# A change to a kernel

A Trainium2 kernel in raw Bass. Each change is traced through the code before it is run; then its result is given, and at the end why.

## The inputs

From the reference program:

~~~python
D_MODEL = 1024
BATCH = 1
SEQ = 256
DEPTH = 1
HGRN_EXPAND = 128
HGRN_WIDTH = D_MODEL
HGRN_HEADS = HGRN_WIDTH // HGRN_EXPAND
HGRN_HEAD_V = HGRN_WIDTH // HGRN_HEADS
HGRN_CHUNK = 16
POOL_WINDOWS = (2, 4, 8, 16)
POOL_GROUPS = len(POOL_WINDOWS)
POOL_WIDTH = D_MODEL
POOL_GROUP_DIM = POOL_WIDTH // POOL_GROUPS
D_FF = 4 * D_MODEL
IN_COLS = 4 * HGRN_WIDTH + POOL_WIDTH + 2 * D_MODEL
DEEPNORM_ALPHA = (2.0 * DEPTH) ** 0.25
DEEPNORM_BETA = (8.0 * DEPTH) ** -0.25
LN_EPS = 1e-5
RMS_EPS = 1e-6
N_MEM = 256
EPS = 1e-6
NEG = -1e30
ROPE_THETA = 10000.0
MOBA_HEADS = 8
MOBA_HD = 64
MOBA_WIDTH = MOBA_HEADS * MOBA_HD
MOBA_BLOCK = 256
MOBA_TOPK = 3
Q_CHUNK = 128
GMLP_GROUPS = 8
GMLP_GD = 64
GMLP_WIDTH = GMLP_GROUPS * GMLP_GD
GMLP_CHUNK = 128
N_BRANCH = 2
IN_COLS_2 = 3 * MOBA_WIDTH + 2 * GMLP_WIDTH + N_BRANCH * D_MODEL
XA_HEADS = 4
XA_HD = 128
XA_WIDTH = XA_HEADS * XA_HD
PEER_HEADS = 8
PEER_NKEYS = 128
PEER_N = PEER_NKEYS * PEER_NKEYS
PEER_DQ = 256
def setup_inputs(seed=0):
    out = dict(first_inputs(seed))
    for name, value in second_inputs(seed + 1).items():
        if name != "x":
            out[name + "_2"] = value
    return out
def setup_inputs(seed=0):
    import zlib
    import numpy as np
    out = dict(_drawn_inputs(seed))
    spreads = {}
    factors = {'lb_logits': 3.216,
     'hgrn_norm_g': 3.805,
     'norm_mix_g_2': 4.353,
     'gmlp_norm_g_2': 6.915,
     'norm_xa_g_2': 8.0,
     'norm_mem_g_2': 8.0,
     'norm_ffn_g_2': 27.84,
     'final_g_2': 31.91}
    for name, (base, spread) in spreads.items():
        noise = np.random.default_rng([zlib.crc32(name.encode()), seed]).standard_normal(out[name].shape)
        drawn = base * np.exp(spread * noise) if base else spread * noise
        out[name] = __import__('jax').numpy.asarray(drawn.astype(out[name].dtype))
    for name, factor in factors.items():
        out[name] = (out[name] * factor).astype(out[name].dtype)
    return out
~~~

## The kernel

This version passes the check below. Parts that the changes do not touch are left out, as marked.

~~~python
from contextlib import ExitStack
import numpy as np
import concourse.bass as bass
import concourse.mybir as mybir
P = 128
T = 256
MT = T // P
D = 1024
DC = D // P
HEADS = 8
CH = 16
NCH = T // CH
# ... lines 13 to 28 left out
STAGES = [
# ... lines 30 to 32 left out
    ("ga2", 4, 4), ("gb2", 4, 4), ("ma", 2, 4), ("gm", 2, 4), ("wo2", 4, 0), ("xq", 2, 2),
    ("xo", 2, 0), ("pq", 8, 16),
# ... lines 35 to 39 left out
    _b, _r = _b + _nb, _r + _ng
NBLOCKS = _b
WIDE, WBLOCKS = {}, {}
_w = 0
for _n, _k in [("i", 2), ("wo", 2), ("down", 8), ("wo2", 2), ("xo", 1)]:
    WIDE[_n], WBLOCKS[_n] = _w, _k
    _w += 4
def half_end(b, h=1):
    return 2 * b + h + 1
def group_end(stage, j):
    nb, ng = GROUPS[stage]
    if ng < nb:
        return half_end(BLOCK[stage] + (nb // ng) * (j + 1) - 1)
    per = ng // nb
    return half_end(BLOCK[stage] + j // per, 1 if per == 1 else (j % per) * 2 // per)
SPLIT, _k = {}, 0
for _n, _p in [("x", 2), ("pooled", 4), ("o", 4), ("m", 4), ("mem", 4), ("ln1", 4), ("h", 16),
               ("h2", 4), ("at", 2), ("gm", 2), ("m2", 4), ("h3", 4), ("ax", 2), ("h4", 4)]:
    SPLIT[_n] = _k
    _k += _p
AUX = {}
_a = 0
for _n, _k in [("kT", 4), ("sc", 4), ("sx", 4), ("U", 2 * NPAIR - 2), ("osum", 1), ("obc", 4), ("memT", 4), ("ln1T", 4),
               ("h2T", 4), ("pv0", 1), ("pv1", 1), ("z", 2), ("h3Ta", 2), ("qTa", 1),
               ("h3Tb", 1), ("xpva", 1), ("h3Tc", 1), ("qTb", 1), ("h4Ta", 2), ("psa", 1), ("xpvb", 1), ("psb", 2), ("h4Tb", 2), ("psc", 13)]:
    AUX[_n] = _a
    _a += _k
VEC = {n: 8 * i for i, n in enumerate(
    ["lb0", "lb1", "hg", "ps", "ln1g", "ln1b", "mixg", "memg"])}
NVEC = 8 * len(VEC)
CON, _c = {}, 0
for _n, _k in [("ident", 128), ("ones", 128), ("amask", 384), ("cmask", 128), ("xmask", 128), ("cos", 256),
               ("sin", 256), ("invc", 64), ("reset", 256), ("iota", 16),
               ("zero", 1)]:
    CON[_n] = (_c, _k)
# ... lines 75 to 111 left out
def build(nc, weights, vecs, consts, xT, x, mem, rows, gws, gbs, subkeys, experts, out):
    ctx = ExitStack()
    with ctx:
        BASE = 16512
        SMALL = 16224
        UB = 8192
        at = [BASE]
        def small(name, shape, dt=F32):
            size = int(np.prod(shape[1:])) * 4
            t = nc.alloc_sbuf_tensor_at(name, shape, dt, offset=at[0])
            at[0] += (size + 31) // 32 * 32
            assert at[0] <= BASE + SMALL, (name, at[0] - BASE)
# ... lines 124 to 155 left out
        S = unit("S", 21, [P, 2, HEADS, P])
# ... lines 157 to 195 left out
        QX = unit("QX", 17, [P, XH, T])
        QN = unit("QN", 18, [P, MT, XH * XHD])
        XS = unit("XS", 19, [P, MT, XH, T])
        XT = unit("XT", 20, [P, XH, 2, T])
        AXo = pair("AXo", 12, 4, 12, 4096)
        H4 = unit("H4", 10, [P, DC, T])
        PQW = {j: unit(f"PQW{j}", u, [P, DC, 256])
               for j, u in ((2, 14), (3, 15), (4, 7), (5, 4), (6, 9), (7, 13))}
        QP = unit("QP", 20, [P, 2, T], off=6144)
        SK = unit("SK", 16, [P, 16, NK])
        SC = unit("SC", 17, [P, MT, 16, NK])
        PQ0 = BLOCK["pq"]
        XO_END = half_end(PQ0 - 1)
        VALUES_END = "values"
# ... lines 210 to 216 stand in the diff
        for n in range(16 * TOPK):
            before_ = None if n in OPENED else _free.pop(0)
            u = OPENED[n][0] if n in OPENED else UNIT_OF[before_]
            _uses[u] = _uses.get(u, 0) + 1
            UNIT_OF.append(u)
            USED_BY.append(before_)
            NTH.append(_uses[u])
            if u != 18:
                _free.append(n)
        R = {u: unit(f"R{u}", u, [P, 2 * D]) for u in sorted(_uses)}
        eq0 = unit("eq0", 17, [P, 2, 16, 16], off=4096)
        DIAG = unit("DIAG", 19, [P, TOPK, P])
        JUNK = unit("JUNK", 20, [P, D])
        YO = unit("YO", 17, [P, MT, D])
# ... lines 231 to 249 left out
        cand = small("cand", [P, 16, 16])
        eq = unit("eq", 20, [P, 2, 16, 16], off=4096)
        tv = small("tv", [P, 2, 16])
        ti = small("ti", [P, 2, 16], U32)
        tif = small("tif", [P, 2, 16])
        cv = small("cv", [P, 16])
        cp = small("cp", [P, 2, 16], U32)
        cpf = small("cpf", [P, 2, 16])
        ef = small("ef", [P, 2, 16])
        gx = small("gx", [P, 16])
        gs = small("gs", [P, 2])
        psum = ctx.enter_context(nc.psum_tensor("ps", [P, 8, 512], F32))
        def bank(r):
            return psum[:, r % 2, :]
        def aux(a):
            return psum[:, 2 + a % 2, :]
        TURNED = ("ln1T", "h2T")
        def norm_turn(m, q):
            return ("h3Ta", q) if m == 0 else (("h3Tb", "h3Tc")[q], 0)
        def aux_bank(name, j):
            if name == "h4Ta":
                return psum[:, 4 + j, :]
            return psum[:, 2 + j, :] if name in TURNED and j >= 2 else aux(AUX[name] + j)
        def scores_of(j, m):
            i = QUERIES.index((j, m))
            return ("psa", 0) if i == 0 else ("psb", i - 1) if i < 3 else ("psc", i - 3)
        def wait_query(eng, j, m):
            if m:
                eng.wait_ge(gemm_done, half_end(PQ0 + j))
            else:
                eng.wait_ge(half_done, 5 + j)
            return bank(RING["pq"] + QUERIES.index((j, m)))[:, 0:T]
        raw_ready = [sem(f"raw_ready{s}") for s in range(4)]
        hi_ready, lo_ready = sem("hi_ready"), sem("lo_ready")
        split_hi, split_lo = sem("split_hi"), sem("split_lo")
# ... lines 285 to 339 left out
        def has_hi(eng, name, j):
            eng.wait_ge(split_hi, SPLIT[name] + j + 1)
        def has_lo(eng, name, j):
            eng.wait_ge(split_lo, SPLIT[name] + j + 1)
# ... lines 344 to 364 left out
        def _(sp):
# ... lines 366 to 392 left out
            load(BLOCK["xq"] + 1, (BLOCK["xq"] + 1) % 4, half_end(BLOCK["wo2"] + 1))
# ... lines 394 to 396 left out
            for j in range(2):
                load(BLOCK["xo"] + j, (BLOCK["xo"] + j) % 4, half_end(BLOCK["wo2"] + 2 + j))
# ... lines 399 to 411 left out
        def _(pe):
# ... lines 413 to 439 left out
            def halves_of(kind, dst, s, op, ready, need=None, first=True, last=True, k0=0, mid=None):
                for h in range(2):
# ... lines 442 to 444 left out
                    if need:
                        has_lo(pe, *need[h])
# ... lines 447 to 452 left out
            def query(j, m, hs=(0, 1)):
                i, b = QUERIES.index((j, m)), PQ0 + j
                r = RING["pq"] + i
                w = raw[b % 4] if j < 2 else PQW[j]
                for h in hs:
                    if h == 0:
                        free_bank(r)
                        pe.wait_ge(*((raw_ready[b % 4], 16 * (b // 4 + 1)) if j < 2 else (pq_in[j], 16)))
                    if j == 0:
                        wait_aux(pe, ("h4Ta", "h4Tb")[m], h)
                    for c in range(2):
                        for k in range(4 * h, 4 * h + 4):
                            mm = pe.matmul(bank(r)[:, c * P:(c + 1) * P], w[:, k, c * P:(c + 1) * P],
                                           H4[:, k, m * P:(m + 1) * P], start=(c == 0 and k == 0),
                                           stop=(k == 7), skip_group_check=True)
                    if m:
                        mm.then_inc(gemm_done, 1)
                    elif h:
                        mm.then_inc(half_done, 1)
            def head_scores(j, m):
                i = QUERIES.index((j, m))
                wait_drained(pe, "pq", i)
                if i == 0:
                    pe.wait_ge(sk_in, 16)
                dst = free_aux(*scores_of(j, m))
                for c in range(2):
                    mm = pe.matmul(dst[:, c * P:(c + 1) * P], QP[:, c, m * P:(m + 1) * P],
                                   SK[:, 2 * j + c, :], start=True, stop=True)
                mm.then_inc(aux_done, 1)
            def wide_groups(stage, op, name=None, mid=None):
                for g in range(2):
                    if mid and g == 1:
                        mid()
                    for k in range(WBLOCKS[stage]):
                        b = BLOCK[stage] + WBLOCKS[stage] * g + k
                        for h in range(2):
                            w = take(b % 4, half_end(b, h))
                            if name and g == 0:
                                has_lo(pe, name, 2 * k + h)
# ... lines 492 to 503 left out
            def halves(stage, j, op, kind, need=None):
                b = BLOCK[stage] + j
                for h in range(2):
                    r = RING[stage] + 2 * j + h
                    w = take(b % 4, half_end(b, h))
                    if need and h == 0:
                        has_lo(pe, need, 1)
                    free_bank(r)
                    kind(bank(r), w, op, range(4 * h, 4 * h + 4), k0=-4 * h).then_inc(gemm_done, 1)
            def free_aux(name, j=0):
                a = AUX[name] + j
                if name == "h4Ta":
                    wait_wide(pe, "xo", 1 + j)
# ... lines 517 to 624 left out
            def pool_groups(h):
                b = BLOCK["pool"]
                w = take(b % 4, half_end(b, h))
                for g in (2 * h, 2 * h + 1):
                    has_lo(pe, "pooled", g)
# ... lines 630 to 654 left out
            has_lo(pe, "mem", 3)
# ... lines 656 to 676 left out
            one("q2", 0, opC, across, first_of("h2"))
# ... lines 678 to 750 left out
            for j in range(2):
                halves("ma", j, AT, across, "at")
            for j in range(2):
                halves("gm", j, GM, across, "gm")
# ... lines 755 to 773 left out
            def both_sides(stage, op, name):
                nk = WBLOCKS[stage]
                for k in range(nk):
                    b = BLOCK[stage] + k
                    for h in range(2):
                        w = take(b % 4, half_end(b, h))
                        has_lo(pe, name, 2 * k + h)
# ... lines 781 to 787 left out
                                                   skip_group_check=True)
                        mm.then_inc(gemm_done, 1)
            def turn_side(name, j, m, q, n_gain):
                dst = free_aux(name, j)
                pe.wait_ge(xn_gain, n_gain)
                for n in range(4):
                    mm = pe.transpose(dst[:, n * P:(n + 1) * P],
                                      XN[:, m, (4 * q + n) * P:(4 * q + n + 1) * P], ident)
                mm.then_inc(aux_done, 1)
            def cross_query(m, pieces):
                r = RING["xq"] + m
                for k, h in pieces:
                    b = BLOCK["xq"] + k
                    if (k, h) == (0, 0):
                        free_bank(r)
                    w = take(b % 4, half_end(b, h))
                    has_lo(pe, "h3", 2 * m + k)
                    for i in (2 * h, 2 * h + 1):
                        for n, (a, o) in enumerate(parts(w, opB)):
                            mm = pe.matmul(bank(r), o[:, 4 * k + i, m * P:(m + 1) * P],
                                           a[:, 2 * i:2 * i + 2, :].rearrange("p a b -> p (a b)"),
                                           start=(k == 0 and i == 0 and n == 0),
                                           stop=(k == 1 and i == 3 and n == 2), skip_group_check=True)
                    if m:
                        mm.then_inc(gemm_done, 1)
                    elif (k, h) == (1, 1):
                        mm.then_inc(half_done, 1)
            def query_turn(m):
                wait_drained(pe, "xq", m)
                transposes(("qTa", "qTb")[m], 0, [QN[:, m, h * P:(h + 1) * P] for h in range(XH)])
            def cross_scores(m, n):
                wait_wide(pe, "wo2", 3 + m)
                wait_drained(pe, ("xka", "xkb")[n], 0)
# ... lines 821 to 842 left out
            both_sides("wo2", opC, "m2")
            side_half("wo2", opC, 1, 0, 0, 0)
            side_half("wo2", opC, 1, 0, 0, 1)
            turn_side("h3Ta", 0, 0, 0, 1)
            side_half("wo2", opC, 1, 0, 1, 0)
            side_half("wo2", opC, 1, 0, 1, 1)
            cross_query(0, [(0, 0), (0, 1)])
            turn_side("h3Ta", 1, 0, 1, 2)
            side_half("wo2", opC, 1, 1, 0, 0)
            cross_query(0, [(1, 0), (1, 1)])
            side_half("wo2", opC, 1, 1, 0, 1)
            query_turn(0)
            side_half("wo2", opC, 1, 1, 1, 0)
            cross_scores(0, 0)
            cross_scores(0, 1)
            side_half("wo2", opC, 1, 1, 1, 1)
            turn_side("h3Tb", 0, 1, 0, 3)
            cross_turn(0, 0)
            cross_turn(0, 1)
            cross_query(1, [(0, 0)])
            cross_values(0)
            turn_side("h3Tc", 0, 1, 1, 4)
            cross_query(1, [(0, 1), (1, 0), (1, 1)])
            has_lo(pe, "ax", 0)
            side("xo", AXo, 0, 0)
            query_turn(1)
            side("xo", AXo, 1, 0)
            turn_side("h4Ta", 0, 0, 0, 5)
            cross_scores(1, 0)
            cross_scores(1, 1)
            turn_side("h4Ta", 1, 0, 1, 6)
            query(0, 0)
            head_scores(0, 0)
            cross_turn(1, 0)
            cross_turn(1, 1)
            query(1, 0, (0,))
            cross_values(1)
            query(1, 0, (1,))
            head_scores(1, 0)
            has_lo(pe, "ax", 1)
# ... lines 883 to 892 stand in the diff
                for k in range(*PICKS[it][g]):
                    rows_ = wait_row(pe, it, k)
                    for n in range(2):
                        mm = pe.matmul(psum[:, 4 + 2 * m + n, :], DIAG[:, k, :],
                                       rows_[:, D + n * 512:D + (n + 1) * 512],
                                       start=(it % 8 == 0 and k == 0), stop=True,
# ... lines 899 to 914 stand in the diff
            for it in range(1, 6):
                one_, two_ = QUERIES[2 * it + 4:2 * it + 6]
                for g in range(8):
                    sums(it, g)
                    if g in (0, 1):
                        query(*one_, (g,))
                    if g == 3:
                        head_scores(*one_)
                    if g in (3, 4):
                        query(*two_, (g - 3,))
                    if g == 6:
                        head_scores(*two_)
            for it in range(6, 15):
                for g in range(8):
                    sums(it, g)
            for g in range(len(PICKS[15]) - 1):
                sums(15, g)
        @block.scalar
        def _(act):
# ... lines 934 to 947 left out
            def upper_half(b, h):
                split_to[0] = b
                upper(b % 4, 16 * (b // 4 + 1), halves_=(h,))
# ... lines 951 to 970 left out
            act.activation(lbd[:, :], lbd[:, :], ACT.Exp).then_inc(lb_exp, 1)
# ... lines 972 to 979 left out
            act.activation(EG[:, :, :], G[:, :, :], ACT.Exp).then_inc(eg_ready, 1)
            act.activation(KI[:, :, :], G[:, :, :], ACT.Exp, scale=-1.0).then_inc(ki_exp, 1)
# ... lines 982 to 984 left out
            act.activation(KE[:, :, :], KE[:, :, :], ACT.Exp).then_inc(ke_exp, 1)
# ... lines 986 to 1001 left out
            for st_, dst in (("og", OG), ("ga", GA), ("gb", GB)):
# ... lines 1003 to 1005 left out
                for j in range(4):
# ... lines 1007 to 1009 left out
                    if (st_, j) == ("gb", 2):
                        act.wait_ge(o_var, 1)
                        act.activation(st16[:, :], st16[:, :], ACT.Sqrt).then_inc(o_std, 1)
                        has_lo(act, "pooled", 3)
# ... lines 1014 to 1027 left out
            act.activation(mrs[:, :], mrs[:, :], ACT.Sqrt).then_inc(mem_sd, 1)
# ... lines 1029 to 1038 left out
            act.activation(rst[:, :], rst[:, :], ACT.Sqrt).then_inc(ln_std, 1)
# ... lines 1040 to 1064 left out
            act.activation(rst[:, :], rst[:, :], ACT.Sqrt).then_inc(ln_std, 1)
            def warm(func):
                st.then(act.activation(lbd[:, 2:3], C("zero"), func))
            def root(n):
                act.wait_ge(rms_ms, n)
                act.activation(rst[:, :], rst[:, :], ACT.Sqrt).then_inc(rms_sd, 1)
# ... lines 1071 to 1099 left out
            def exps(a):
                act.wait_ge(att_max, a + 1)
                for h in range(4):
                    for m in range(MT):
                        sl = slice(0, P) if m == 0 else slice(P, 3 * P)
                        ins = act.activation(AS[:, h, sl], AS[:, h, sl], ACT.Exp,
# ... lines 1106 to 1113 left out
            warm(ACT.Exp)
# ... lines 1115 to 1130 left out
            act.activation(ssq[:, :, 2], ssq[:, :, 2], ACT.Sqrt).then_inc(gv_sd, 1)
# ... lines 1132 to 1143 left out
            ahead(BLOCK["gm"] + 1)
            for j in range(4):
                act.wait_ge(m2_ready, j + 1)
                hi_of(j, AM[:, j], opC)
                if j:
                    ahead(BLOCK["wo2"] + j - 1)
# ... lines 1150 to 1152 left out
            ahead(BLOCK["wo2"] + 3)
            act.wait_ge(gemm_done, half_end(BLOCK["gm"] + 1))
            act.dma_start(SK[:, :, :], subkeys).then_inc(sk_in, 16)
            xq, xo = BLOCK["xq"], BLOCK["xo"]
            def square_side(stage, n, m, g):
                wait_wide(act, stage, n)
                ins = act.activation(XS[:, m].rearrange("p h t -> p (h t)")[:, 512 * g:512 * g + 512],
                                     XR[:, m, 512 * g:512 * g + 512], ACT.Square, scale=float(D) ** -0.5,
                                     accum_out=ssq[:, m, g:g + 1])
                if g:
                    ins.then_inc(xn_sq, 1)
                else:
                    st.do(ins)
            def root_side(turn, m):
                act.wait_ge(xn_ms, turn)
                act.activation(rst[:, m:m + 1], rst[:, m:m + 1], ACT.Sqrt).then_inc(xn_sd, 1)
            def hi_side(m, q):
                act.activation(opB[0][:, 4 * q:4 * q + 4, m * P:(m + 1) * P],
                               v3(batch(act, *norm_turn(m, q)), 4), ACT.Copy).then_inc(split_hi, 1)
            def cross_rows(m):
                if m:
                    act.wait_ge(gemm_done, half_end(xq + 1))
                else:
                    act.wait_ge(half_done, 2)
                act.wait_ge(xn_r, 1 + m)
                drain(act.activation(QN[:, m, :], bank(RING["xq"] + m), ACT.Copy, scale=rst[:, m:m + 1]),
                      "xq", m)
# ... lines 1180 to 1182 left out
            def cross_exps(m, n):
                act.wait_ge(att_max, 3 + 2 * m + n)
                for h in range(2):
                    i = 4 * m + 2 * n + h
                    ins = act.activation(XS[:, m, 2 * n + h, :], psum[:, 4 + 2 * m + n, h * T:(h + 1) * T],
                                         ACT.Exp, bias=amx[:, i:i + 1], scale=float(XHD) ** -0.5,
                                         accum_out=asm[:, i:i + 1])
                    if h == 0:
                        st.do(ins)
                ins.then_inc(att_exp, 1)
            def cross_turned(m, n):
                act.wait_ge(quad_done, 7 + 4 * m + n)
                act.activation(XT[:, 2 * n:2 * n + 2, :, m * P:(m + 1) * P],
                               psum[:, 4 + 2 * m + n, :].rearrange("p (h s t) -> p h s t", h=2, s=2),
                               ACT.Copy).then_inc(xt_second if n else att_t, 1)
            def values_hi(m):
                act.activation(AXo[0][:, :, m * P:(m + 1) * P], v3(batch(act, ("xpva", "xpvb")[m]), 4),
                               ACT.Copy).then_inc(split_hi, 1)
            def rows_across(name, m):
                drain_aux(act.activation(H4[:, 0:4, m * P:(m + 1) * P], v3(batch(act, name, 0), 4),
                                         ACT.Copy), name, 0)
            warm(ACT.Sqrt)
# ... lines 1205 to 1216 stand in the diff
            cross_exps(0, 0)
            cross_exps(0, 1)
# ... lines 1219 to 1244 stand in the diff
                drain_aux(act.activation(SC[:, m, 2 * j:2 * j + 2, :], v3(batch(act, *name)[:, 0:T], 2),
                                         ACT.Copy, scale=rst[:, m:m + 1]), *name)
            def gate_exp(it):
                act.wait_ge(top_v, it + 1)
                act.activation(gx[:, :], cv[:, :], ACT.Exp, bias=gs[:, 0:1],
                               accum_out=gs[:, 1:2]).then_inc(top_e, 1)
            def activate(it, g):
                par, (k0, k1) = it % 2, PICKS[it][g]
                act.wait_ge(dot_done, it * TOPK + k1)
                act.activation(act_d[:, par, k0:k1], dots[:, par, k0:k1], ACT.Gelu_apprx_tanh,
                               scale=rst[:, it // 8:it // 8 + 1]).then_inc(gelu_done, 1)
                if it == 15 and k0 == TOPK - 1:
                    return
                act.wait_ge(coef_ready, 8 * it + g + 1)
                if it > 0:
                    act.wait_ge(up_done, (it - 1) * TOPK + k1)
                for k in range(k0, k1):
                    ins = act.activation(DIAG[:, k, :], ident, ACT.Copy, scale=coef[:, par, k:k + 1])
                ins.then_inc(dg_ready, 1)
            def queries(j, m):
                drain(act.activation(QP[:, :, m * P:(m + 1) * P], v3(wait_query(act, j, m), 2), ACT.Copy),
                      "pq", QUERIES.index((j, m)))
            queries(0, 0)
            head_scores(0, 0)
            cross_turned(1, 0)
            cross_turned(1, 1)
            values_hi(1)
# ... lines 1272 to 1294 stand in the diff
            gate_exp(2)
            head_scores(1, 1)
            activate(0, 7)
            def square(m, part, cs):
                return act.activation(YO[:, m, cs], XR[:, m, cs], ACT.Square, scale=float(D) ** -0.5,
                                      accum_out=ssq[:, m, part:part + 1])
            def last_root(m):
                act.wait_ge(fin_ms, m + 1)
                act.activation(rst[:, m:m + 1], rst[:, m:m + 1], ACT.Sqrt).then_inc(fin_sd, 1)
            for it in range(1, 15):
                one_, two_ = QUERIES[2 * it + 4:2 * it + 6] if it < 6 else (None, None)
                for g in range(8):
                    activate(it, g)
                    if one_ and g == 2:
                        queries(*one_)
                    if one_ and g == 3:
                        head_scores(*one_)
                    if two_ and g == 5:
                        queries(*two_)
                    if two_ and g == 6:
                        head_scores(*two_)
                    if it < 14 and g == 4:
                        gate_exp(it + 2)
# ... lines 1318 to 1322 left out
            for g in range(len(PICKS[15])):
                activate(15, g)
            warm(ACT.Sqrt)
# ... lines 1326 to 1335 left out
        def _(dve):
# ... lines 1337 to 1339 left out
            def lower(j, src, op, name):
                has_hi(dve, name, j)
# ... lines 1342 to 1348 left out
            def lo_turned(name, batch_, j, op, gain=None):
# ... lines 1350 to 1352 left out
                else:
                    has_hi(dve, name, j)
# ... lines 1355 to 1654 left out
            for j in range(4):
                pa = batch(dve, "ln1T", j)
                if j >= 2:
                    has_lo(dve, "ln1", j - 2)
# ... lines 1659 to 1749 left out
            def att_out(a):
                pa = batch(dve, f"pv{a}")
                drain_aux(lower(a, v3(pa, 2), AT, "at"), f"pv{a}")
                lo_drained("at", f"pv{a}", 0)
# ... lines 1754 to 1766 left out
            for n in range(2):
# ... lines 1768 to 1780 left out
                lo_of(n, zb, GM, "gm")
            ahead_low(BLOCK["ma"] + 1)
            wait_stage(dve, "gb2", 4)
            for j in range(4):
                if j % 2 == 0:
                    ahead_low(BLOCK["gm"] + j // 2)
# ... lines 1787 to 1790 left out
            for j in range(4):
                pb = group(dve, "gm", j)
                drain(dve.tensor_tensor(AM[:, j], v3(pb, 2), GB2[:, 2 * j:2 * j + 2, :], ALU.mult),
                      "gm", j)
                wait_drained(dve, "gm", j)
                dve.tensor_tensor(AM[:, j], AM[:, j], MA[:, 2 * j:2 * j + 2, :], ALU.add
                                  ).then_inc(m2_ready, 1)
                lo_of(j, AM[:, j], opC, "m2")
                if j:
                    ahead_low(BLOCK["wo2"] + j - 1)
            def low(b, h):
                low_to[0] = b
                low_half(b % 4, half_end(b, h), h)
            def residual_side(stage, n, m, g):
                if stage == "wo2" and g == 0:
                    dve.wait_ge(gemm_done, half_end(BLOCK["wo2"] + 1))
                elif m:
                    dve.wait_ge(gemm_done, half_end(BLOCK["wo2"] + 3 if stage == "wo2" else BLOCK["xo"] + g))
                else:
                    dve.wait_ge(half_done, 1 if stage == "wo2" else 3 + g)
                xs = XR[:, m, 512 * g:512 * g + 512]
                dve.tensor_tensor(xs, xs, psum[:, 4 + 2 * m + g, :], ALU.add).then_inc(wide_drained, 1)
                wait_wide(dve, stage, n)
            def gain_side(row, m, g):
                cs = slice(512 * g, 512 * g + 512)
                dve.tensor_tensor(XN[:, m, cs], XR[:, m, cs], LNR[:, row, cs], ALU.mult).then_inc(xn_gain, 1)
            def mean_side(turn, m):
                dve.wait_ge(xn_sq, turn)
                dve.tensor_scalar(rst[:, m:m + 1], ssq[:, m, 0:1], ssq[:, m, 1:2], RMS_EPS, ALU.add, ALU.add
                                  ).then_inc(xn_ms, 1)
            def inverse_side(turn, m):
                dve.wait_ge(xn_sd, turn)
                dve.reciprocal(rst[:, m:m + 1], rst[:, m:m + 1]).then_inc(xn_r, 1)
            def lo_side(m, q):
                j = 2 * m + q
                pa = batch(dve, *norm_turn(m, q))
                has_hi(dve, "h3", j)
                sl = (slice(None), slice(4 * q, 4 * q + 4), slice(m * P, (m + 1) * P))
                drain_aux(dve.tensor_tensor(opB[1][sl], v3(pa, 4), opB[0][sl], ALU.subtract), *norm_turn(m, q))
                lo_drained("h3", *norm_turn(m, q))
            def cross_max(m, n):
                i = 4 * m + 2 * n
                dve.wait_ge(quad_done, (5, 6, 9, 10)[2 * m + n])
                st.then(dve.tensor_reduce(amx[:, i:i + 2], v3(psum[:, 4 + 2 * m + n, :], 2), AX, ALU.max))
                dve.tensor_scalar(amx[:, i:i + 2], amx[:, i:i + 2], -float(XHD) ** -0.5, None, ALU.mult
                                  ).then_inc(att_max, 1)
            def cross_weights(m, n):
                i = 4 * m + 2 * n
                dve.wait_ge(att_exp, 3 + 2 * m + n)
                st.then(dve.reciprocal(asm[:, i:i + 2], asm[:, i:i + 2]))
                xs = XS[:, m, 2 * n:2 * n + 2, :]
                dve.tensor_tensor(xs, xs, asm[:, i:i + 2].rearrange("p (a b) -> p a b", b=1)
                                  .broadcast_to([P, 2, T]), ALU.mult).then_inc(att_p, 1)
            def cross_turned(m, n):
                dve.wait_ge(quad_done, 7 + 4 * m + n)
                dve.tensor_copy(XT[:, 2 * n:2 * n + 2, :, m * P:(m + 1) * P],
                                psum[:, 4 + 2 * m + n, :].rearrange("p (h s t) -> p h s t", h=2, s=2)
                                ).then_inc(xt_second, 1)
            def values_lo(m):
                name = ("xpva", "xpvb")[m]
                pa = batch(dve, name)
                has_hi(dve, "ax", m)
                ts = slice(m * P, (m + 1) * P)
                drain_aux(dve.tensor_tensor(AXo[1][:, :, ts], v3(pa, 4), AXo[0][:, :, ts], ALU.subtract), name)
                lo_drained("ax", name, 0)
            def rows_across(name, m):
                drain_aux(dve.tensor_copy(H4[:, 4:8, m * P:(m + 1) * P], v3(batch(dve, name, 1), 4)), name, 1)
            xq, xo = BLOCK["xq"], BLOCK["xo"]
            low(BLOCK["wo2"] + 3, 0)
            dve.wait_ge(rows2_in, 16)
            residual_side("wo2", 1, 0, 0)
            gain_side(0, 0, 0)
            low(BLOCK["wo2"] + 3, 1)
# ... lines 1864 to 1878 stand in the diff
            cross_weights(0, 1)
            lo_side(1, 0)
            cross_turned(0, 1)
# ... lines 1882 to 1905 stand in the diff
            cflat = cand[:, :, :].rearrange("p a b -> p (a b)")
            eq3 = eq[:, :, :, :].rearrange("p q a b -> p (q a) b")
            def top_a(it):
                wait_aux(dve, *scores_of(it % 8, it // 8))
                for vals, idx, src, work in firsts(it):
                    st.do(dve.max(vals[:, 0:8], src))
                st.sync()
                for vals, idx, src, work in firsts(it):
                    st.do(dve.match_replace(work, vals[:, 0:8], src, LOWEST))
                st.sync()
            def top_b(it):
                for vals, idx, src, work in firsts(it):
                    st.do(dve.max(vals[:, 8:16], work))
# ... lines 1919 to 1923 left out
            def top_c(it, more=True):
                b16 = [P, 16, 16]
                st.do(dve.tensor_copy(tif[:, :, :], ti[:, :, :]))
                st.then(dve.tensor_tensor(
                    cand[:, :, :], tv[:, 0, :].rearrange("p (a b) -> p a b", b=1).broadcast_to(b16),
                    tv[:, 1, :].rearrange("p (a b) -> p a b", a=1).broadcast_to(b16), ALU.add))
                st.then(dve.max(cv[:, 0:8], cflat))
                if more:
                    st.then(dve.match_replace(sW[:, :], cv[:, 0:8], cflat, LOWEST))
            def top_d(it, more=True):
                st.do(dve.max(cv[:, 8:16], sW[:, :]))
                if more:
                    st.do(dve.max_index(cp[:, 0, 0:8], cv[:, 0:8], cflat))
                st.sync()
                st.then(dve.max_index(cp[:, 0, 8:16], cv[:, 8:16], sW[:, :]))
                dve.tensor_scalar(gs[:, 0:1], cv[:, 0:1], -1.0, None, ALU.mult).then_inc(top_v, 1)
# ... lines 1940 to 1978 left out
            def dot_rows(it, g):
                for k in range(*PICKS[it][g]):
                    rows_ = wait_row(dve, it, k)
                    dve.tensor_tensor_reduce(
                        out=JUNK[:, :], in0=rows_[:, 0:D], in1=XN[:, it // 8, :], scale=1.0,
                        scalar=0.0, op0=ALU.mult, op1=ALU.add,
                        accum_out=dots[:, it % 2, k:k + 1]).then_inc(dot_done, 1)
                    dve.wait_ge(dot_done, it * TOPK + (k + 1))
            def coefs(it, g):
                ks = slice(*PICKS[it][g])
                dve.wait_ge(gelu_done, 8 * it + g + 1)
                dve.tensor_tensor(coef[:, it % 2, ks], act_d[:, it % 2, ks], GW[:, it, ks], ALU.mult
                                  ).then_inc(coef_ready, 1)
            def added(m, cs):
                return dve.tensor_tensor(XR[:, m, cs], XR[:, m, cs], psum[:, 4 + 2 * m:6 + 2 * m, :].rearrange(
                    "p a b -> p (a b)")[:, cs], ALU.add)
            top_a(0)
            top_b(0)
            top_c(0, False)
            st.then(dve.max_index(cp[:, 0, 0:8], cv[:, 0:8], cflat))
            top_decode(0, slice(0, 8))
            values_lo(1)
            st.then(dve.match_replace(sW[:, :], cv[:, 0:8], cflat, LOWEST))
            top_d(0, False)
            top_decode(0, slice(8, 16))
# ... lines 2004 to 2030 stand in the diff
            dot_rows(0, 5)
            top_b(2)
            coefs(0, 5)
            top_c(2)
            dot_rows(0, 6)
            top_d(2)
            coefs(0, 6)
            top_e_(2)
            top_f(2)
            dot_rows(0, 7)
            top_g(2)
            coefs(0, 7)
            top_h(2)
            for it in range(1, 14):
                dot_rows(it, 0)
                top_a(it + 2)
                coefs(it, 0)
                dot_rows(it, 1)
                top_b(it + 2)
                coefs(it, 1)
                dot_rows(it, 2)
                top_c(it + 2)
                coefs(it, 2)
                dot_rows(it, 3)
                top_d(it + 2)
                coefs(it, 3)
                dot_rows(it, 4)
                top_e_(it + 2)
                coefs(it, 4)
                dot_rows(it, 5)
                top_f(it + 2)
                coefs(it, 5)
                dot_rows(it, 6)
                top_g(it + 2)
                coefs(it, 6)
                dot_rows(it, 7)
                coefs(it, 7)
                top_h(it + 2)
            for g in range(8):
                dot_rows(14, g)
# ... lines 2071 to 2073 left out
                coefs(14, g)
# ... lines 2075 to 2084 left out
            for g in range(last + 1):
                dot_rows(15, g)
                coefs(15, g)
# ... lines 2088 to 2206 left out
~~~

## The check

Each version is built for the chip and then run in the instruction-level simulator with its race detector on. The run must end, and the outputs must be finite and agree with the reference within bounds. A version can fail by a data race, a semaphore race, a deadlock, NaN or inf, wrong values, a read of memory that it has not written, or a refusal by the build. The simulator fills memory that was never written with NaN and refuses most reads of bytes that still belong to an earlier tile.

## Change 1, to the kernel above

~~~diff
--- before.py
+++ after.py
@@ -210,7 +210,7 @@
         OPENED = {0: (11, None), 1: (18, None), 2: (8, VALUES_END)}
         for n, u in enumerate((1, 2, 5, 6, 12)):
             OPENED[3 + n] = (u, XO_END)
-        for n, u, j in ((10, 3, 0), (19, 0, 1), (35, 14, 2), (52, 15, 3), (69, 7, 4), (86, 4, 5), (99, 9, 6),
+        for n, u, j in ((14, 3, 0), (22, 0, 1), (35, 14, 2), (52, 15, 3), (69, 7, 4), (86, 4, 5), (99, 9, 6),
                         (103, 13, 7), (104, 10, 7)):
             OPENED[n] = (u, half_end(PQ0 + j))
         UNIT_OF, USED_BY, NTH, _free, _uses = [], [], [], [], {}
@@ -883,10 +883,6 @@
             side("xo", AXo, 0, 1)
             side("xo", AXo, 1, 1)
             query(2, 0)
-            head_scores(2, 0)
-            turn_side("h4Tb", 0, 1, 0, 7)
-            turn_side("h4Tb", 1, 1, 1, 8)
-            query(3, 0)
             def sums(it, g):
                 m = it // 8
                 pe.wait_ge(dg_ready, 8 * it + g + 1)
@@ -899,16 +895,21 @@
                                        skip_group_check=True)
                     mm.then_inc(up_done, 1)
             sums(0, 0)
+            head_scores(2, 0)
+            turn_side("h4Tb", 0, 1, 0, 7)
+            turn_side("h4Tb", 1, 1, 1, 8)
+            sums(0, 1)
+            query(3, 0, (0,))
+            sums(0, 2)
+            query(3, 0, (1,))
             head_scores(3, 0)
+            sums(0, 3)
             query(0, 1)
-            sums(0, 1)
-            sums(0, 2)
+            sums(0, 4)
             head_scores(0, 1)
-            sums(0, 3)
             query(1, 1, (0,))
-            sums(0, 4)
+            sums(0, 5)
             query(1, 1, (1,))
-            sums(0, 5)
             sums(0, 6)
             head_scores(1, 1)
             sums(0, 7)
@@ -1205,12 +1206,12 @@
             square_side("wo2", 1, 0, 0)
             ahead(xq)
             hi_side(0, 0)
-            square_side("wo2", 2, 1, 0)
             upper_half(xq + 1, 0)
-            square_side("wo2", 3, 0, 1)
             upper_half(xq + 1, 1)
+            square_side("wo2", 2, 0, 1)
             hi_side(0, 1)
             root_side(1, 0)
+            square_side("wo2", 3, 1, 0)
             cross_rows(0)
             cross_across(0)
             warm(ACT.Exp)
@@ -1219,26 +1220,27 @@
             hi_side(1, 0)
             cross_turned(0, 0)
             upper_half(xo, 0)
+            values_hi(0)
+            hi_side(1, 1)
+            upper_half(xo, 1)
+            square_side("wo2", 4, 1, 1)
+            warm(ACT.Sqrt)
+            root_side(2, 1)
+            cross_rows(1)
+            upper_half(xo + 1, 0)
+            upper_half(xo + 1, 1)
             act.wait_ge(xn_gain, 4)
             act.dma_start(LNR[:, 0, :], rows[7:8, :].rearrange("a n -> (a n)").partition_broadcast(P)
                           ).then_inc(rows2_in, 16)
-            square_side("wo2", 4, 1, 1)
-            warm(ACT.Sqrt)
-            hi_side(1, 1)
-            root_side(2, 1)
-            values_hi(0)
-            upper_half(xo, 1)
-            upper_half(xo + 1, 0)
-            upper_half(xo + 1, 1)
-            cross_rows(1)
             cross_across(1)
             square_side("xo", 1, 0, 0)
+            warm(ACT.Exp)
             rows_across("h4Ta", 0)
             square_side("xo", 2, 0, 1)
-            root_side(3, 0)
-            warm(ACT.Exp)
             cross_exps(1, 0)
             cross_exps(1, 1)
+            warm(ACT.Sqrt)
+            root_side(3, 0)
             def head_scores(j, m):
                 name = scores_of(j, m)
                 act.wait_ge(xn_r, 3 + m)
@@ -1272,23 +1274,23 @@
             queries(1, 0)
             head_scores(1, 0)
             gate_exp(0)
-            warm(ACT.Sqrt)
+            queries(2, 0)
+            activate(0, 0)
+            head_scores(2, 0)
             square_side("xo", 3, 1, 0)
             square_side("xo", 4, 1, 1)
+            activate(0, 1)
+            rows_across("h4Tb", 1)
+            queries(3, 0)
+            activate(0, 2)
+            warm(ACT.Sqrt)
             root_side(4, 1)
-            queries(2, 0)
-            head_scores(2, 0)
-            rows_across("h4Tb", 1)
-            activate(0, 0)
-            queries(3, 0)
-            activate(0, 1)
+            gate_exp(1)
             head_scores(3, 0)
+            activate(0, 3)
             queries(0, 1)
-            gate_exp(1)
-            activate(0, 2)
+            activate(0, 4)
             head_scores(0, 1)
-            activate(0, 3)
-            activate(0, 4)
             activate(0, 5)
             queries(1, 1)
             activate(0, 6)
@@ -1864,15 +1866,15 @@
             low(xq, 0)
             lo_side(0, 0)
             low(xq, 1)
-            residual_side("wo2", 2, 1, 0)
-            residual_side("wo2", 3, 0, 1)
+            residual_side("wo2", 2, 0, 1)
             gain_side(0, 0, 1)
             low(xq + 1, 0)
             lo_side(0, 1)
             low(xq + 1, 1)
             mean_side(1, 0)
+            residual_side("wo2", 3, 1, 0)
+            inverse_side(1, 0)
             gain_side(0, 1, 0)
-            inverse_side(1, 0)
             cross_max(0, 0)
             cross_max(0, 1)
             cross_weights(0, 0)
@@ -1882,24 +1884,24 @@
             residual_side("wo2", 4, 1, 1)
             gain_side(0, 1, 1)
             low(xo, 0)
+            values_lo(0)
             lo_side(1, 1)
+            low(xo, 1)
             mean_side(2, 1)
-            values_lo(0)
             inverse_side(2, 1)
-            low(xo, 1)
             low(xo + 1, 0)
             low(xo + 1, 1)
             residual_side("xo", 1, 0, 0)
             gain_side(1, 0, 0)
             residual_side("xo", 2, 0, 1)
             gain_side(1, 0, 1)
+            cross_max(1, 0)
             rows_across("h4Ta", 0)
-            mean_side(3, 0)
-            inverse_side(3, 0)
-            cross_max(1, 0)
             cross_max(1, 1)
             cross_weights(1, 0)
             cross_weights(1, 1)
+            mean_side(3, 0)
+            inverse_side(3, 0)
             def firsts(it):
                 return [(tv[:, q, :], ti[:, q, :], SC[:, it // 8, 2 * (it % 8) + q, :],
                          sW[:, q * NK:(q + 1) * NK]) for q in range(2)]
@@ -2004,27 +2006,27 @@
             top_h(0)
             top_a(1)
             top_b(1)
+            dot_rows(0, 0)
             residual_side("xo", 3, 1, 0)
+            residual_side("xo", 4, 1, 1)
+            coefs(0, 0)
             gain_side(1, 1, 0)
-            residual_side("xo", 4, 1, 1)
             gain_side(1, 1, 1)
+            dot_rows(0, 1)
             mean_side(4, 1)
-            dot_rows(0, 0)
+            coefs(0, 1)
+            top_c(1)
+            top_d(1)
+            dot_rows(0, 2)
             inverse_side(4, 1)
             rows_across("h4Tb", 1)
-            top_c(1)
-            coefs(0, 0)
-            dot_rows(0, 1)
-            top_d(1)
-            coefs(0, 1)
-            dot_rows(0, 2)
+            coefs(0, 2)
             top_e_(1)
             top_f(1)
-            coefs(0, 2)
             dot_rows(0, 3)
             top_g(1)
+            coefs(0, 3)
             top_h(1)
-            coefs(0, 3)
             dot_rows(0, 4)
             top_a(2)
             coefs(0, 4)
~~~

### Trace

1. Hunks in order.
 - `OPENED`: units 3 and 4-slot 0 open at rows 14 and 22, not 10 and 19.
 - PE: `sums(0, g)` is interleaved with `query(3, 0)` halves. This touches banks 4 and 5, `dg_ready`, `half_done` and the aux banks.
 - ACT, wo2: `square_side` takes sides in the order (0,0), (0,1), (1,0), (1,1). `values_hi(0)` goes before `hi_side(1, 1)`. The LNR DMA and the table warms move.
 - ACT, first picks: `activate(0, 0..2)`, `queries`, the xo squares and `root_side(4, 1)` are reordered.
 - DVE, wo2: the residual order changes to match. `values_lo(0)` goes before `lo_side(1, 1)`. `mean_side(3, 0)` moves later.
 - DVE, first picks: `dot_rows`, `coefs`, `mean_side(4, 1)` and `inverse_side(4, 1)` are reordered.

2. Does the row pool run dry with later openings? Rows 0 to 7 are opened, and all but row 1 (unit 18) are appended to `_free`, giving 7 entries. Rows 8 to 13 each pop one entry and append one, so `_free.pop(0)` never finds an empty list. Row 8 takes row 0's buffer, which the early sums use. `R` is built from the same units.

3. Do the wide counts still match their sides? DVE now drains wo2 as n=1 (0,0), n=2 (0,1), n=3 (1,0), n=4 (1,1). ACT uses 1, 2, 3, 4 for the same sides. PE `cross_scores(0, n)` waits for `wait_wide(pe, "wo2", 3 + m)` = 3 and writes banks 4 and 5. Those banks are sides (0,0) and (0,1), drained at 1 and 2. `cross_scores(1, n)` waits for 4, which covers banks 6 and 7.

4. Do `xn_gain` and `xn_sq` keep their meaning? The gains stay in the order (0,0), (0,1), (1,0), (1,1), so `turn_side` values 1 to 4 hold. `xn_sq` rises only at g=1: (0,1) gives 1 and (1,1) gives 2. `mean_side(1, 0)` and `mean_side(2, 1)` read the right columns. The LNR row-0 overwrite still sits behind `act.wait_ge(xn_gain, 4)`.

5. The split counters are cumulative: `SPLIT` places the four `h3` values just before the two `ax` values. Call the h3 base B. `has_lo(pe, "h3", 3)` waits for B+4, and `has_hi(dve, "ax", 0)` waits for B+5. On ACT, `values_hi(0)` now makes B+4 and `hi_side(1, 1)` makes B+5. `values_lo(0)` thus waits for both, and the h3Tc turn reaches ACT without needing it, since xpva and h3Tc have opposite aux parity. That part does not block.

6. What of `split_lo`? If `lo_drained` adds one to it, `values_lo(0)` makes B+4 while `lo_side(1, 1)` has not yet written `opB[1][:, 4:8, 128:256]`. PE `cross_query(1, ...)` with k=1 waits only for B+4 and reads that region, so it would be unordered with the write. The body of `lo_drained` is left out, so this stays a serious but conditional data race.

7. DIAG and XS share unit 19. `square_side("xo", 3, 1, 0)` and `("xo", 4, 1, 1)` write bytes 4096 to 8191, which are DIAG rows 8 to 15. `activate(0, 0)` writes the first picks' rows before them. The `PICKS` values are left out; with two picks per group these are rows 0 and 1, clear of the squares.

8. First picks, group 0. ACT runs `queries(2, 0)`, which waits for `half_done` 7, and PE gives that in `query(2, 0)` before `sums(0, 0)`. `activate(0, 0)` waits for `coef_ready` 1. DVE runs `dot_rows(0, 0)`, two xo residuals whose PE work is earlier, then `coefs(0, 0)`. `dg_ready` reaches 1 and `sums(0, 0)` runs. Banks 4 and 5 were turned out as h4Ta, whose drain `query(0, 0)` awaited.

9. Group 1. `head_scores(2, 0)` on PE follows `sums(0, 0)`, and ACT asks for it after `activate(0, 0)`. ACT's `head_scores` waits for `xn_r` 3, made by `inverse_side(3, 0)`, which is earlier on DVE. DVE does `dot_rows(0, 1)`, `mean_side(4, 1)` (needs `xn_sq` 4, from ACT's squares before `activate(0, 1)`), then `coefs(0, 1)`. `dg_ready` reaches 2 and PE passes `sums(0, 1)`. PE then issues `query(3, 0, (0,))`.

10. Group 2, PE against ACT. PE's next call is `sums(0, 2)`: `pe.wait_ge(dg_ready, 8 * it + g + 1)` = 3. Only after it comes `query(3, 0, (1,))`, whose `elif h: mm.then_inc(half_done, 1)` is the one increment of that query, since h=0 gives none. ACT after `activate(0, 1)` runs `rows_across("h4Tb", 1)`, then `queries(3, 0)`. That calls `wait_query`: `eng.wait_ge(half_done, 5 + j)` = 8.
 - The count is consistent: wo2 side 1, `cross_query(0)` 2, xo sides 3 and 4, queries 0, 1, 2 give 5, 6, 7. Query 3 alone gives 8.
 - The third `dg_ready` comes from `activate(0, 2)`, which stands after `queries(3, 0)` on ACT.
 - So PE waits for ACT's `activate(0, 2)`, and ACT waits for PE's second half of query 3. Neither moves. The old code issued the whole of `query(3, 0)` before any `sums`, so this cycle did not exist.

11. Could another engine raise either count? The printed increments of `dg_ready` are only in `activate`. The later `half_done` sources with m=0 on PE all lie behind `sums(0, 2)`; `query(0, 1)` and later queries raise `gemm_done`.

12. DVE against ACT shows a second cycle. DVE order is `dot_rows(0, 2)`, `inverse_side(4, 1)`, `rows_across`, `coefs(0, 2)`. `inverse_side` waits for `xn_sd` 4, made by `root_side(4, 1)`. On ACT that follows `activate(0, 2)`, which contains `act.wait_ge(coef_ready, 8 * it + g + 1)` = 3, made by `coefs(0, 2)`. Even without step 10 ACT and DVE would stop here. The old order had `root_side(4, 1)` before `activate(0, 0)`.

13. After that point `gate_exp(1)` and `top_d(1)` are in workable order (DVE computes `top_v` 2 before `inverse_side`), and groups 3 to 7 are not reached.

14. Ranking. Steps 10 and 12 are cycles on every schedule, and each is closed by printed waits and printed program order. The possible race of step 6 would come earlier in time but rests on the unseen `lo_drained`. The forecast is a hang in the first group of picks, with an earlier race report on `opB[1]` as the main alternative.

Verdict before the run: it deadlocks (chance of passing: 2 in 100).

### Result

The version failed with a data race.

~~~text
RaceCondition: Single-core race (core 0)
WRITE(opB_lo_66) without proper synchronization with prior op READ(opB_lo_66) which is PE instruction #4489, but this WRITE is only synchronized with PE instructions through #4482.
Prior Instruction I-4832 :  PE Matmult wait:S[split_lo]>=54 out=[dt.float32@ps_set+512:[[4096, 128], [1, 512]]] in=[dt.float32r@w_hi0_59_set:[[2048, 128], [1, 512]], dt.float32r@opB_lo_66_set+1152:[[2048, 128], [1, 128]]] start_tensor_calc=False stop_tensor_calc=False tile_size=(128, 128) tile_position=(0, 0) 
Current Instruction I-8995 : DVE TensorTensor wait:S[split_hi]>=54 out=[dt.float32r@opB_lo_66_set+1152:[[2048, 128], [256, 4], [1, 128]]] in=[dt.float32@ps_set+1024:[[4096, 128], [1, 512]], dt.float32r@opB_hi_65_set+1152:[[2048, 128], [256, 4], [1, 128]]] op=AluOpType.subtract  update:S[aux_drained0]++1
~~~

## Trying a fix

Step 6: `values_lo(0)` supplies `split_lo` 54, so PE I-4832 reads `opB_lo_66`+1152 before DVE I-8995 in `lo_side(1, 1)` writes it. The h3 split must precede ax on ACT and DVE. The cycles of steps 10 and 12 need `queries(3, 0)` and `inverse_side(4, 1)` later.

~~~diff
--- before.py
+++ after.py
@@ -1221,6 +1221,6 @@
             cross_turned(0, 0)
             upper_half(xo, 0)
+            hi_side(1, 1)
             values_hi(0)
-            hi_side(1, 1)
             upper_half(xo, 1)
             square_side("wo2", 4, 1, 1)
@@ -1282,6 +1282,6 @@
             activate(0, 1)
             rows_across("h4Tb", 1)
+            activate(0, 2)
             queries(3, 0)
-            activate(0, 2)
             warm(ACT.Sqrt)
             root_side(4, 1)
@@ -1885,6 +1885,6 @@
             gain_side(0, 1, 1)
             low(xo, 0)
+            lo_side(1, 1)
             values_lo(0)
-            lo_side(1, 1)
             low(xo, 1)
             mean_side(2, 1)
@@ -2019,7 +2019,7 @@
             top_d(1)
             dot_rows(0, 2)
-            inverse_side(4, 1)
             rows_across("h4Tb", 1)
             coefs(0, 2)
+            inverse_side(4, 1)
             top_e_(1)
             top_f(1)
~~~

Counts 54 and 55 again mean the last h3 split and the first ax split on both engines. `coefs(0, 2)` now needs no later root, and `activate(0, 2)` releases `sums(0, 2)` before ACT asks for query 3. Groups 3 to 7 trace through without a cycle. The remaining risk is in left-out row loads, `PICKS` and helpers, which the earlier race kept from being reached; a pass is likelier than not. Chance of passing: 80 in 100.

The patched version passed the check.

The run confirms that the patched order passes the check; it was not run on a chip. The swap on DVE cures the reported race. The swap on ACT has to go with it: otherwise `has_hi(dve, "h3", 3)` in `lo_side(1, 1)` would be met at 54 by `values_hi(0)`, before `hi_side(1, 1)` had written the high part. The patch gives up placing the first `ax` split ahead of the last `h3` split. It also moves `queries(3, 0)` and `inverse_side(4, 1)`, which the change had already moved later, behind `activate(0, 2)` and `coefs(0, 2)`. It keeps the rest of the change. The waits could instead be renumbered to the new order, but `SPLIT` holds one base for each name, so new bases alone cannot place an `ax` part between two `h3` parts. No hunk was tested alone, so the ACT swap and the two cycle repairs are not proven singly.

## Why change 1 failed

The rule comes from `has_lo` and `has_hi`, which add `SPLIT[name] + j + 1` on one cumulative count: a wait for n covers a part only if that part is among the first n produced. Producing the parts in table order ensures this, and the old order on DVE and ACT did so.

A second rule serves the two cycles: an engine must not wait for work that another engine issues only after a wait which itself needs work that the first engine has yet to issue. Those cycles follow from printed lines; no run reached them.

A chip would be harmed too. The Trainium skill's overview says engines run in parallel and synchronize only through semaphores, so the matmul could use stale low parts.

The trace in hindsight. Step 14 went wrong: the hang was ranked first because its cycles are certain, though step 6 had named the reported race and it lies earlier in the program. Step 6 held it conditional on the left-out `lo_drained`. Yet `has_lo` adds `SPLIT[name] + j + 1` for `h3` and `ax` alike, which fits one count for each part.

Step 5 was right that the high side does not block. It did not test `has_hi(dve, "h3", j)` in `lo_side(1, 1)`, where 54 is met by `values_hi(0)`, but the wait for 55 in `values_lo(0)`, which it did state, covers that read.

Step 1 misnames the second opening: row 22 opens unit 0, and there is no "4-slot 0".

Step 11 is loose: any later query with m=0 would raise `half_done`, not `gemm_done`.

The patched version has neither cycle of steps 10 and 12: `activate(0, 2)` precedes `queries(3, 0)`, and `inverse_side(4, 1)` follows `coefs(0, 2)`.

To carry over. When a change reorders producers that share one cumulative semaphore, recompute which producer makes each awaited count, on the high and low sides alike. When several faults follow, rank first the one that execution reaches first.
